# A change to a kernel

A Trainium2 kernel in Tile for eight cores. Each change is traced through the code before it is run; then its result is given, and at the end why.

## The reference

~~~python
import jax, jax.numpy as jnp
from jax import lax
import numpy as np
D_MODEL = 1024
BATCH = 1
SEQ = 1024
DEPTH = 1
CHUNK = 64
D_MIX = D_MODEL
D_HGRN = D_MIX // 2
D_CONV = D_MIX - D_HGRN
HGRN_HEAD_DIM = 128
HGRN_HEADS = D_HGRN // HGRN_HEAD_DIM
CONV_WIDTH = 3
CONV_GROUPS = 8
EPS = 1e-6
IN_COLS = 4 * D_HGRN + 4 * D_CONV
kernel_name = "hgrn2_shortconv_parallel_hybrid"
def rmsnorm(x, g):
    xf = x.astype(jnp.float32)
    y = xf * lax.rsqrt(jnp.mean(xf * xf, axis=-1, keepdims=True) + EPS)
    return (y * g.astype(jnp.float32)).astype(x.dtype)
def grouped_rmsnorm(x, g, n_groups):
    bsz, s, w = x.shape
    xf = x.astype(jnp.float32).reshape(bsz, s, n_groups, w // n_groups)
    y = xf * lax.rsqrt(jnp.mean(xf * xf, axis=-1, keepdims=True) + EPS)
    return (y.reshape(bsz, s, w) * g.astype(jnp.float32)).astype(x.dtype)
def hgrn2_chunkwise(q, log_f, k, v):
    bsz, s, h, dk = q.shape
    dv = v.shape[-1]
    nc = s // CHUNK
    def split(t):
        return t.reshape(bsz, nc, CHUNK, h, t.shape[-1]).transpose(0, 3, 1, 2, 4)
    q, log_f, k, v = (split(t).astype(jnp.float32) for t in (q, log_f, k, v))
    b = jnp.cumsum(log_f, axis=3)
    g = b[..., -1:, :]
    q_dec = q * jnp.exp(b)
    k_inv = k * jnp.exp(-b)
    k_end = k * jnp.exp(g - b)
    causal = jnp.tril(jnp.ones((CHUNK, CHUNK), dtype=bool))
    scores = jnp.einsum('bhnck,bhnsk->bhncs', q_dec, k_inv)
    scores = jnp.where(causal, scores, 0.0)
    o_intra = jnp.einsum('bhncs,bhnsv->bhncv', scores, v)
    chunk_update = jnp.einsum('bhnsk,bhnsv->bhnkv', k_end, v)
    chunk_decay = jnp.exp(g[..., 0, :])
    def step(state, inp):
        dec, upd = inp
        return dec[..., None] * state + upd, state
    s0 = jnp.zeros((bsz, h, dk, dv), jnp.float32)
    _, s_before = lax.scan(step, s0, (jnp.moveaxis(chunk_decay, 2, 0),
                                      jnp.moveaxis(chunk_update, 2, 0)))
    s_before = jnp.moveaxis(s_before, 0, 2)
    o_inter = jnp.einsum('bhnck,bhnkv->bhncv', q_dec, s_before)
    o = o_intra + o_inter
    return o.transpose(0, 2, 3, 1, 4).reshape(bsz, s, h, dv)
def causal_depthwise_conv(u, w):
    c = u.shape[-1]
    return lax.conv_general_dilated(
        u, w.astype(u.dtype)[:, None, :], window_strides=(1,),
        padding=[(CONV_WIDTH - 1, 0)],
        dimension_numbers=('NWC', 'WIO', 'NWC'), feature_group_count=c)
def setup_float32(seed: int = 0) -> dict:
    key = jax.random.key(0)
    ks = jax.random.split(key, 9)
    f32 = jnp.float32
    x = jax.random.normal(ks[0], (BATCH, SEQ, D_MODEL), f32)
    norm_gain = 1.0 + 0.02 * jax.random.normal(ks[1], (DEPTH, D_MODEL), f32)
    w_in = jax.random.normal(ks[2], (DEPTH, D_MODEL, IN_COLS), f32) * D_MODEL ** -0.5
    lb_logits = 1.0 + 0.1 * jax.random.normal(ks[3], (DEPTH + 1, D_HGRN), f32)
    conv_w = jax.random.normal(ks[4], (DEPTH, CONV_WIDTH, D_CONV), f32) * CONV_WIDTH ** -0.5
    hgrn_norm_gain = 1.0 + 0.02 * jax.random.normal(ks[5], (DEPTH, D_HGRN), f32)
    conv_norm_gain = 1.0 + 0.02 * jax.random.normal(ks[6], (DEPTH, D_CONV), f32)
    w_out = jax.random.normal(ks[7], (DEPTH, D_MIX, D_MODEL), f32) * D_MIX ** -0.5
    final_norm_gain = 1.0 + 0.02 * jax.random.normal(ks[8], (D_MODEL,), f32)
    return {"x": x, "norm_gain": norm_gain, "w_in": w_in, "lb_logits": lb_logits,
            "conv_w": conv_w, "hgrn_norm_gain": hgrn_norm_gain,
            "conv_norm_gain": conv_norm_gain, "w_out": w_out,
            "final_norm_gain": final_norm_gain}
def reference_float32(x, norm_gain, w_in, lb_logits, conv_w, hgrn_norm_gain,
              conv_norm_gain, w_out, final_norm_gain):
    bsz, s, _ = x.shape
    lower_bounds = jnp.cumsum(jax.nn.softmax(lb_logits.astype(jnp.float32), axis=0), axis=0)
    splits = [D_HGRN, 2 * D_HGRN, 3 * D_HGRN, 4 * D_HGRN,
              4 * D_HGRN + D_CONV, 4 * D_HGRN + 2 * D_CONV, 4 * D_HGRN + 3 * D_CONV]
    for l in range(DEPTH):
        h = rmsnorm(x, norm_gain[l])
        proj = jnp.einsum('bsd,dc->bsc', h, w_in[l])
        q, f_logit, i_in, z_a, u, gate_b, gate_c, z_b = jnp.split(proj, splits, axis=-1)
        lb = lower_bounds[l]
        f = lb + (1.0 - lb) * jax.nn.sigmoid(f_logit.astype(jnp.float32))
        log_f = jnp.log(f)
        k = 1.0 - f
        hs = (bsz, s, HGRN_HEADS, HGRN_HEAD_DIM)
        o_a = hgrn2_chunkwise(q.reshape(hs), log_f.reshape(hs), k.reshape(hs), i_in.reshape(hs))
        o_a = grouped_rmsnorm(o_a.reshape(bsz, s, D_HGRN).astype(x.dtype),
                              hgrn_norm_gain[l], HGRN_HEADS)
        o_a = o_a * jax.nn.silu(z_a)
        y_b = gate_b * causal_depthwise_conv(gate_c * u, conv_w[l])
        o_b = grouped_rmsnorm(y_b, conv_norm_gain[l], CONV_GROUPS) * jax.nn.silu(z_b)
        mixed = jnp.concatenate([o_a, o_b], axis=-1)
        x = x + jnp.einsum('bsc,cd->bsd', mixed, w_out[l])
    return rmsnorm(x, final_norm_gain)
_drawn_inputs = setup_float32
def setup_float32(seed=0):
    import zlib
    import numpy as np
    out = dict(_drawn_inputs(seed))
    spreads = {}
    factors = {}
    for name, (base, spread) in spreads.items():
        noise = np.random.default_rng([zlib.crc32(name.encode()), seed]).standard_normal(out[name].shape)
        drawn = base * np.exp(spread * noise) if base else spread * noise
        out[name] = __import__('jax').numpy.asarray(drawn.astype(out[name].dtype))
    for name, factor in factors.items():
        out[name] = (out[name] * factor).astype(out[name].dtype)
    return out
def setup_inputs():
    return {k: jnp.asarray(v).astype(jnp.bfloat16) for k, v in setup_float32(0).items()}
def reference(**inputs):
    out = reference_float32(**{k: v.astype(jnp.float32) for k, v in inputs.items()})
    return jax.tree.map(lambda v: v.astype(jnp.bfloat16), out)
~~~

## The kernel

This version passes the check below.

~~~python
import ml_dtypes
import numpy as np
import concourse.bass as bass
import concourse.tile as tile
from concourse import masks
from concourse import mybir
from concourse.kernels.custom_comms.operand import DstId, remote_transfer
from concourse.libnrt import (
    TRN2_NUM_CORES_PER_NODE,
    PhysicalAddress,
    get_dma_mask_from_physical,
    logical_to_physical_core_id,
)
NODE = TRN2_NUM_CORES_PER_NODE
FP = mybir.dt.float32
BF = mybir.dt.bfloat16
ACT = mybir.ActivationFunctionType
ALU = mybir.AluOpType
P = 128
T = 512
EPS = 1e-6
def input_shard_spec():
    pair = "hbm"
    return {
        "x": (None, ("core_a", "core_b"), None),
        "lb_logits": (None, pair),
        "conv_w": (None, None, pair),
        "hgrn_norm_gain": (None, pair),
        "conv_norm_gain": (None, pair),
    }
def _peer(node, lg, rank):
    src = logical_to_physical_core_id(lg, node, trn_type="TRN2")
    dst = logical_to_physical_core_id(lg - lg % 8 + rank, node, trn_type="TRN2")
    pa = PhysicalAddress.from_phys(dst)
    return DstId(rid=pa.rid, pnc=pa.pnc), get_dma_mask_from_physical(src, dst)
def _pick(mask, taken, n):
    free = [e for e in range(16) if (mask & ~taken) >> e & 1][:n]
    assert len(free) == n
    return sum(1 << e for e in free)
def kernel(tc: tile.TileContext, ins: dict, outs: list) -> None:
    nc = tc.nc
    x = ins["x"][0]
    w_in = ins["w_in"][0]
    w_out = ins["w_out"][0]
    out = outs[0][0]
    s = np.arange(P)
    tri = (s[:, None] % 64 <= s[None, :64]).astype(np.float32)
    blk = (s[:, None] // 64 == s[None, :] // 64).astype(np.float32) / 64.0
    ctab = nc.inline_tensor(np.concatenate([tri, blk], axis=1).astype(ml_dtypes.bfloat16), name="ctab")
    with (
        tc.sbuf_pool(name="sb", bufs=1) as sb,
        tc.psum_pool(name="ps", bufs=8) as ps,
    ):
        def bank(shape, dt=FP, name="bank"):
            return ps.tile(shape, dt, name=name, tag="bank")
        E = mybir.EngineType
        ms = tc.manual_schedule(engines={E.Activation, E.PE, E.DVE, E.Pool})
        ms.__enter__()
        nc.scalar.preload_act_table_set("silu_and_others")
        flat = lambda ap: ap.rearrange("p a c -> p (a c)")
        xt = []
        h_t = nc.tensor.partition_id() % 2
        xt = [sb.tile([P, 1024], BF, name=f"x{m}") for m in range(2)]
        nc.sync.dma_start(out=xt[0][:], in_=x[0:P, :])
        rows_g = sb.tile([8, P], BF, name="rows_g")
        NR = 14
        rows = sb.tile([NR, P], BF, name="rows")
        cst = sb.tile([P, 320], BF, name="cst")
        warm = sb.tile([P, T], BF, name="warm")
        nc.vector.memset(warm[:], 0.0)
        nc.scalar.dma_start(out=rows_g[:], in_=ins["norm_gain"][0].rearrange("(r c) -> r c", c=P))
        nc.scalar.dma_start(out=xt[1][:], in_=x[P : 2 * P, :])
        masks.make_identity(nc, cst[:, 0:P])
        nc.scalar.dma_start(out=rows[0:4, :], in_=ins["lb_logits"].rearrange("l (i c) -> (l i) c", c=P))
        nc.gpsimd.dma_start(out=rows[4:6, :], in_=ins["hgrn_norm_gain"].rearrange("l (i c) -> (l i) c", c=P))
        nc.gpsimd.dma_start(out=rows[6:8, :], in_=ins["conv_norm_gain"].rearrange("l (i c) -> (l i) c", c=P))
        nc.gpsimd.dma_start(out=rows[8:14, :], in_=ins["conv_w"][0].rearrange("j (i c) -> (j i) c", c=P))
        ident = cst[:, 0:128]
        tri2 = cst[:, 128:192]
        blkones = cst[:, 192:320]
        pid = nc.sync.partition_id()
        h_s = pid % 2
        col = dict(q=0, f=1, i=2, za=3, u=4, b=5, c=6, zb=7)
        w_v = w_in.rearrange("(k p) c -> p k c", p=P)
        W = {g: sb.tile([P, 8, 256], BF, name=f"w_{g}") for g in col}
        def load_w(g):
            for ks in (slice(0, 4), slice(4, 8)) if g == "f" else (slice(0, 8),):
                nc.sync.dma_start(out=W[g][:, ks, :], in_=w_v[:, ks, bass.ds(h_s * 256 + col[g] * 512, 256)])
        for g in ("f", "i", "q", "u", "c", "b", "zb", "za"):
            load_w(g)
            if g == "i":
                nc.sync.dma_start(out=cst[:, P:], in_=ctab[:, :])
        wo = sb.tile([P, 8, 1024], BF, name="wo")
        def load_wo(which):
            for n in which:
                row = ((h_s * 2 + n % 4) % 4) * P + n // 4 * 512
                nc.sync.dma_start(out=wo[:, n, :], in_=w_out[bass.ds(row, P), :])
        PK = 132
        pk_w = sb.tile([P, PK], FP, name="pk")
        s_in_w = sb.tile([P, 3, PK], FP, name="s_in")
        pk = pk_w[:].bitcast(BF)
        s_in = s_in_w[:].bitcast(BF)
        mix_in = [sb.tile([P, 2, P], BF, name=f"mix_in{i}") for i in range(2)]
        rb = sb.tile([P, 8, 1024], BF, name="rb")
        nhalf = sb.tile([P, 1], FP, name="nhalf")
        nc.gpsimd.memset(nhalf[:], -0.5)
        nc.gpsimd.memset(s_in_w[:], 0.0)
        coll = tc.collective(
            replica_groups=[list(range(8))],
            shared_outs=[s_in_w[:], mix_in[0][:], mix_in[1][:], rb[:]],
            sems=13,
        )
        cc = coll.__enter__()
        sem_s = cc.sems[0]
        sem_m = cc.sems[1:3]
        sem_o = [None] + list(cc.sems[3:10])
        sem_h = [None] + list(cc.sems[10:13])
        def arms():
            for arm in tc.SwitchCoreId([mybir.EngineType.Pool], n=4 * NODE):
                yield arm.node_id_4 & 1, arm.logical, arm.logical % 8
        ones = sb.tile([P, P], BF, name="ones")
        nc.vector.memset(ones[:], 1.0 / P)
        unit = sb.tile([P, P], BF, name="unit")
        nc.vector.memset(unit[:], 1.0)
        epst = sb.tile([P, 1], FP, name="epst")
        nc.vector.memset(epst[:], EPS)
        reset = sb.tile([P, 2, P], BF, name="reset")
        nc.vector.memset(reset[:], 1.0)
        nc.vector.memset(reset[:, :, 0:1], 0.0)
        sc = sb.tile([P, 4, P], BF, name="sc")
        nc.vector.memset(sc[:], 0.0)
        par_g = sb.tile([P, 8], FP, name="par_g")
        par = sb.tile([P, NR], FP, name="par")
        gain_a = lambda i: par[:, 4 + i : 5 + i]
        gain_b = lambda i: par[:, 6 + i : 7 + i]
        cw = lambda j, i: par[:, 8 + 2 * j + i : 9 + 2 * j + i]
        lbd = sb.tile([P, 5, 2], FP, name="lbd")
        fa = lambda i: lbd[:, 2, i : i + 1]
        fb = lambda i: lbd[:, 3, i : i + 1]
        nfb = lambda i: lbd[:, 4, i : i + 1]
        hT = sb.tile([P, 8, 256], BF, name="hT")
        ss = sb.tile([P, 4], FP, name="ss")
        rs = sb.tile([P, 2], FP, name="rs")
        diag = [sb.tile([P, P], BF, name=f"diag{m}") for m in range(2)]
        junk = [sb.tile([P, 1024], BF, name=f"junk{m}") for m in range(2)]
        wb = bank([P, T])
        for _ in range(3):
            nc.tensor.matmul(wb[:], warm[:, 0:P], warm[:], start=True, stop=True)
        def stat(m, cut):
            nc.scalar.activation(
                junk[m][:, 0:cut], xt[m][:, 0:cut], ACT.Square, scale=1.0 / 32, accum_out=ss[:, m : m + 1])
            if cut < 1024:
                nc.vector.scalar_tensor_tensor(
                    junk[m][:, cut:], xt[m][:, cut:], 1.0 / 1024, xt[m][:, cut:], ALU.mult, ALU.mult,
                    accum_out=ss[:, m + 2 : m + 3])
        def root(m, cut):
            c = ss[:, m : m + 1]
            if cut < 1024:
                nc.vector.tensor_scalar(c, c, ss[:, m + 2 : m + 3], EPS, ALU.add, ALU.add)
            else:
                nc.gpsimd.tensor_tensor(c, c, epst[:], ALU.add)
            nc.gpsimd.tensor_tensor(rs[:, m : m + 1], c, nhalf[:], ALU.pow)
        pp = bank([P, 8], BF)
        def trans(m):
            for k in range(8):
                if m == 0 and k == 4:
                    nc.tensor.transpose(pp[:, 0:8], rows_g[:], cst[0:8, 0:8])
                nc.tensor.matmul(
                    tp[2 * m + k // 4][:, k % 4, :], xt[m][:, k * P : (k + 1) * P], ident, start=True, stop=True)
        def evac_dve(m, k, n):
            nc.vector.tensor_tensor(
                hT[:, k : k + n, m * P : (m + 1) * P], tp[2 * m + k // 4][:, k % 4 : k % 4 + n, :],
                par_g[:, k : k + n].unsqueeze(2).to_broadcast([P, n, P]), ALU.mult)
        def evac_act(m, k):
            nc.scalar.activation(
                hT[:, k, m * P : (m + 1) * P], tp[2 * m + k // 4][:, k % 4, :], ACT.Copy, scale=par_g[:, k : k + 1])
        th = sb.tile([P, T], FP, name="th")
        lf = sb.tile([P, T], FP, name="lf")
        kk = sb.tile([P, T], FP, name="kk")
        b = sb.tile([P, 4, P], FP, name="b")
        be = sb.tile([P, 4, P], FP, name="be")
        enb = sb.tile([P, T], FP, name="enb")
        eb = sb.tile([P, 4, P], FP, name="eb")
        kinv = sb.tile([P, T], BF, name="kinv")
        rsb = sb.tile([P, 256], BF, name="rsb")
        tp = [bank([P, 4, P]) for _ in range(4)]
        pp2 = bank([P, NR], BF)
        CUT = 640
        stat(0, CUT)
        trans(0)
        root(0, CUT)
        nc.vector.tensor_copy(par_g[:], pp[:, 0:8])
        evac_dve(0, 0, 4)
        stat(1, 1024)
        trans(1)
        evac_dve(0, 4, 4)
        root(1, 1024)
        for k in (6, 7):
            evac_act(1, k)
        evac_dve(1, 0, 4)
        evac_dve(1, 4, 2)
        for m in range(2):
            nc.scalar.activation(diag[m][:], ident, ACT.Copy, scale=rs[:, m : m + 1])
        def raw(k):
            return hT[:, k, :]
        def full(k):
            return hn[:, k, :]
        def proj(acc, g, i, rhs, ks=range(8)):
            for k in ks:
                nc.tensor.matmul(acc, W[g][:, k, i * P : (i + 1) * P], rhs(k), start=(k == 0), stop=(k == 7))
        rs_ps = bank([P, 256])
        f_ps = [bank([P, 256]) for _ in range(2)]
        def f_part(m, i, ks=(0, 1, 2, 3, 6, 4, 5, 7)):
            t_ = slice(m * P, (m + 1) * P)
            for k in ks:
                nc.tensor.matmul(
                    f_ps[i][:, t_], W["f"][:, k, i * P : (i + 1) * P], hT[:, k, t_], start=(k == 0), stop=(k == 7))
        for ks in (range(4), range(4, 8)):
            for i in range(2):
                f_part(0, i, ks)
        f_part(1, 0)
        for m in range(2):
            nc.tensor.matmul(rs_ps[:, m * P : (m + 1) * P], unit[:], diag[m][:], start=True, stop=True)
        nc.tensor.transpose(pp2[:], rows[:], cst[0:NR, 0:NR])
        nc.vector.tensor_copy(par[:], pp2[:])
        nc.vector.tensor_sub(lbd[:, 0, :], par[:, 0:2], par[:, 2:4])
        f_part(1, 1)
        nc.scalar.copy(rsb[:], rs_ps[:])
        nc.scalar.activation(lbd[:, 1, :], lbd[:, 0, :], ACT.Tanh, scale=0.5)
        v_ps = bank([P, 2, 256])
        for m in range(2):
            for k in range(8):
                nc.tensor.matmul(v_ps[:, m, :], hT[:, k, m * P : (m + 1) * P], W["i"][:, k, :], start=(k == 0), stop=(k == 7))
        for i in range(2):
            sl = slice(i * 256, (i + 1) * 256)
            nc.vector.tensor_tensor(th[:, sl], f_ps[i][:], rsb[:], ALU.mult)
            nc.scalar.activation(th[:, sl], th[:, sl], ACT.Tanh, scale=0.5)
            if i == 0:
                nc.vector.tensor_scalar(lbd[:, 2, :], lbd[:, 1, :], 0.25, 0.75, ALU.mult, ALU.add)
                nc.vector.tensor_scalar(lbd[:, 3, :], lbd[:, 1, :], -0.25, 0.25, ALU.mult, ALU.add)
                nc.vector.tensor_scalar(lbd[:, 4, :], lbd[:, 1, :], 0.25, -0.25, ALU.mult, ALU.add)
        xr = sb.tile([P, 1024], BF, name="xr")
        fg = sb.tile([P, 1024], BF, name="fg")
        hn = sb.tile([P, 8, 256], BF, name="hn")
        zero = sb.tile([P, 1], FP, name="zero")
        nc.gpsimd.memset(zero[:], 0.0)
        nc.gpsimd.memset(pk_w[:], 0.0)
        rs2 = sb.tile([P, 256], BF, name="rs2")
        nc.gpsimd.tensor_tensor(rs2[:], rsb[:], rsb[:], ALU.mult)
        for k in range(8):
            nc.gpsimd.tensor_tensor(hn[:, k, :], hT[:, k, :], rsb[:], ALU.mult)
        over_heads = lambda row: row.unsqueeze(1).to_broadcast([P, 2, 256])
        heads = lambda ap: ap.rearrange("p (i t) -> p i t", i=2)
        nc.scalar.preload_act_table_set("natural_log_exp_and_others")
        halves = [(slice(i * 256, (i + 1) * 256), slice(2 * i, 2 * i + 2)) for i in range(2)]
        for i, (sl, s2) in enumerate(halves):
            nc.scalar.activation(lf[:, sl], th[:, sl], ACT.Ln, bias=fa(i), scale=fb(i))
            nc.vector.tensor_scalar(kk[:, sl], th[:, sl], nfb(i), fb(i), ALU.mult, ALU.add)
        dcw = sb.tile([P, 6, P], BF, name="dcw")
        for j in range(3):
            for i in range(2):
                nc.vector.tensor_scalar(dcw[:, 2 * j + i, :], ident, cw(j, i), None, ALU.mult)
        v = sb.tile([P, 2, 256], BF, name="v")
        def save_v(m):
            nc.scalar.activation(v[:, m, :], v_ps[:, m, :], ACT.Copy, scale=rs[:, m : m + 1])
        q_ps = bank([P, 2, 256])
        for i in range(2):
            proj(q_ps[:, i, :], "q", i, raw)
        for sl, s2 in halves:
            nc.vector.tensor_tensor_scan(flat(b[:, s2, :]), flat(reset[:]), lf[:, sl], 0.0, ALU.mult, ALU.add)
            nc.vector.tensor_tensor(be[:, s2, :], b[:, s2, :], b[:, s2, 63:64].to_broadcast([P, 2, P]), ALU.subtract)
        for i, (sl, s2) in enumerate(halves):
            save_v(i)
            nc.scalar.activation(enb[:, sl], flat(be[:, s2, :]), ACT.Exp, scale=-1.0)
            nc.vector.tensor_mul(kinv[:, sl], kk[:, sl], enb[:, sl])
        nc.scalar.activation(flat(eb[:]), flat(be[:]), ACT.Exp)
        e63 = sb.tile([P, 4], FP, name="e63")
        nc.scalar.activation(e63[:], b[:, :, 63], ACT.Exp)
        u_p = bank([P, 2, 256])
        for i in range(2):
            proj(u_p[:, i, :], "u", i, raw)
        c_p = bank([P, 2, 256])
        proj(c_p[:, 0, :], "c", 0, raw, range(2))
        kT_ps = bank([P, 4, P], BF)
        for n in range(4):
            nc.tensor.transpose(kT_ps[:, n, :], kinv[:, n * P : (n + 1) * P], ident)
        proj(c_p[:, 0, :], "c", 0, raw, range(2, 8))
        proj(c_p[:, 1, :], "c", 1, raw, range(1))
        kT = sb.tile([P, 4, P], BF, name="kT")
        nc.scalar.copy(kT[:], kT_ps[:])
        us = sb.tile([P, 2, 256], BF, name="us")
        ebr = sb.tile([P, 2, 256], FP, name="ebr")
        nc.gpsimd.tensor_tensor(ebr[:], heads(flat(eb[:])), over_heads(rsb[:]), ALU.mult)
        G = sb.tile([P, 2], FP, name="G")
        nc.vector.tensor_mul(G[:], eb[:, 0::2, 127], e63[:, 1::2])
        GE = sb.tile([P, 2], FP, name="GE")
        nc.gpsimd.tensor_tensor(GE[:], G[:], eb[:, 1::2, 127], ALU.mult)
        nc.vector.tensor_tensor(us[:], u_p[:], over_heads(rs2[:]), ALU.mult)
        up = bank([P, 4, P])
        for n in range(4):
            nc.tensor.matmul(up[:, n, :], kT[:, n, :], v[:, n % 2, n // 2 * P : (n // 2 + 1) * P], start=True, stop=True)
        proj(c_p[:, 1, :], "c", 1, raw, range(1, 8))
        ue = sb.tile([P, 2, P], FP, name="ue")
        X = sb.tile([P, 2, P], BF, name="X")
        nc.vector.tensor_tensor(ue[:], up[:, 1::2, :], eb[:, 1::2, 127:128].to_broadcast([P, 2, P]), ALU.mult)
        pf = sb.tile([P, 4], FP, name="pf")
        nc.gpsimd.tensor_copy(pf[:, 0::2], e63[:, 0::2])
        nc.gpsimd.tensor_tensor(pf[:, 1::2], e63[:, 0::2], G[:], ALU.mult)
        nc.gpsimd.tensor_tensor(pk_w[:, 130:132], pf[:, 1::2], eb[:, 1::2, 127], ALU.mult)
        for i in range(2):
            nc.vector.scalar_tensor_tensor(
                pk[:, i * P : (i + 1) * P], up[:, 2 * i, :], GE[:, i : i + 1], ue[:, i, :], ALU.mult, ALU.add)
        nc.vector.tensor_mul(pk[:, 256:260].rearrange("p (i c) -> p i c", i=2), c_p[:, :, 254:], us[:, :, 254:])
        for i in range(2):
            nc.scalar.activation(X[:, i, :], up[:, 2 * i, :], ACT.Copy, scale=G[:, i : i + 1])
        qd = sb.tile([P, 4, P], BF, name="qd")
        nc.vector.tensor_mul(heads(flat(qd[:])), q_ps[:], ebr[:])
        for node, lg, r in arms():
            tr, taken = [], 0
            for d in (1, 2, 3):
                dst, mask = _peer(node, lg, (r + 2 * d) % 8)
                mk = _pick(mask, taken, 4)
                taken |= mk
                tr.append(remote_transfer(
                    dst_ids=[dst], dma_engine_mask=mk, remote_sem=sem_s.sem,
                    src=pk_w[:] if r + 2 * d < 8 else zero[:], dst=s_in_w[:, d - 1, :] if r + 2 * d < 8 else s_in_w[:, d - 1, 0:1]))
            cc.remote_dma_fused(tr)
        nc.gpsimd.memset(xr[:, 0:1], 0.0)
        nc.sync.dma_start(out=xr[:], in_=x[bass.ds(h_s * P, P), :])
        load_wo([4, 5, 0, 1])
        nc.sync.dma_start(out=fg[:], in_=ins["final_norm_gain"][None, :].to_broadcast([P, 1024]))
        load_wo([6, 7, 2, 3])
        cc.wait_inc(sem_s, 12, acquire=[s_in_w[:]])
        b_p = bank([P, 2, 256])
        proj(b_p[:, 0, :], "b", 0, full)
        proj(b_p[:, 1, :], "b", 1, full, range(2))
        sd_ps = bank([P, 4, 64])
        sf_ps = bank([64, 4, 64])
        for n in range(4):
            lo, hi = kinv[:, n * P : n * P + 64], kinv[:, n * P + 64 : (n + 1) * P]
            nc.tensor.matmul(sd_ps[0:64, n, :], lo, qd[:, n, 0:64], start=True, stop=True)
            nc.tensor.matmul(sd_ps[64:128, n, :], hi, qd[:, n, 64:], start=True, stop=True)
            nc.tensor.matmul(sf_ps[:, n, :], lo, qd[:, n, 64:], start=True, stop=True)
        nc.scalar.copy(sc[0:64, :, 64:], sf_ps[:])
        qf = sb.tile([P, 4, P], BF, name="qf")
        nc.gpsimd.tensor_tensor(qf[:], qd[:], pf[:].unsqueeze(2).to_broadcast([P, 4, P]), ALU.mult)
        cu = sb.tile([P, 2, 258], BF, name="cu")
        nc.vector.tensor_mul(cu[:, :, 2:], c_p[:], us[:])
        for lo in (0, 64):
            part = slice(lo, lo + 64)
            nc.vector.tensor_tensor(
                sc[part, :, part], sd_ps[part], tri2[part].unsqueeze(1).to_broadcast([64, 4, 64]), ALU.mult)
        nc.vector.tensor_copy(cu[:, :, 0:2], s_in[:, 0, 256:260].rearrange("p (i c) -> p i c", i=2))
        sums = [sb.tile([P, 2, P], BF, name=f"sums{j}") for j in range(2)]
        for j in range(2):
            for i in range(2):
                c = slice(i * P, (i + 1) * P)
                nc.vector.scalar_tensor_tensor(
                    sums[j][:, i, :], sums[0][:, i, :] if j else s_in[:, 2, c],
                    s_in_w[:, 1 - j, 130 + i : 131 + i], s_in[:, 1 - j, c],
                    ALU.mult, ALU.add)
        t_b = bank([P, 12])
        t_p = [t_b[:, 0:4].rearrange("p (a c) -> p a c", c=1), t_b[:, 4:12].rearrange("p (a c) -> p a c", c=2)]
        y_ps = bank([P, 2, 256])
        zb_p = [bank([P, 256]) for _ in range(2)]
        o_ps = bank([P, T])
        r_b = bank([P, 4, P])
        za_p = bank([P, 2, 256])
        r_p = [bank([P, 4, P]), r_b]
        proj(b_p[:, 1, :], "b", 1, full, range(2, 8))
        bs = sb.tile([P, 2, 256], FP, name="bs")
        nc.scalar.copy(bs[:], b_p[:])
        proj(zb_p[0][:], "zb", 0, full, range(2))
        for i in range(2):
            for j in range(3):
                nc.tensor.matmul(y_ps[:, i, :], dcw[:, 2 * j + i, :], cu[:, i, j : j + 256], start=(j == 0), stop=(j == 2))
        yb = sb.tile([P, T], BF, name="yb")
        nc.vector.tensor_mul(heads(yb[:]), y_ps[:], bs[:])
        sq_b = sb.tile([P, T], BF, name="sq_b")
        nc.vector.tensor_mul(sq_b[:], yb[:], yb[:])
        blkc = lambda n: slice(n * P, (n + 1) * P)
        for n in range(4):
            nc.tensor.matmul(
                o_ps[:, blkc(n)], v[:, n % 2, n // 2 * P : (n // 2 + 1) * P], sc[:, n, :], start=(n == 0), stop=False, skip_group_check=True)
        for i in range(2):
            nc.tensor.matmul(o_ps[:, blkc(2 * i + 1)], X[:, i, :], qd[:, 2 * i + 1, :], start=False, stop=False, skip_group_check=True)
        for i in range(2):
            nc.tensor.matmul(
                o_ps[:, i * 256 : (i + 1) * 256], sums[1][:, i, :], flat(qf[:, 2 * i : 2 * i + 2, :]),
                start=False, stop=(i == 1), skip_group_check=True)
        sq_a = sb.tile([P, T], BF, name="sq_a")
        nc.scalar.activation(sq_a[:], o_ps[:], ACT.Square)
        lt = sb.tile([P, 12], FP, name="lt")
        rt = sb.tile([P, 4, 2], BF, name="rt")
        rw = [sb.tile([P, 4, g, P // g], BF, name=f"rw{g}") for g in (1, 2)]
        og = sb.tile([P, T], FP, name="og")
        def means(ab):
            sq, col_ = ((sq_a, ones[:, 0:1]) if ab == 0 else (sq_b, blkones[:, 0:P:64]))
            for n in range(4):
                nc.tensor.matmul(t_p[ab][:, n, :], sq[:, blkc(n)], col_, start=True, stop=True)
        def spread(ab):
            for n in range(4):
                nc.tensor.matmul(
                    r_p[ab][:, n, :], flat(rw[ab][:, n]), ident, start=(n == 0), stop=(n == 3), skip_group_check=True)
        cols = [slice(0, 320), slice(320, 672), slice(672, 896), slice(896, 1024)]
        acc = [o_ps[:, 0:320], flat(r_p[0][:])[:, 0:352], y_ps[:, 1, 0:224]]
        def residual(copy, n):
            copy(acc[n], xr[:, cols[n]])
        on = [sb.tile([P, T], BF, name=f"on{ab}") for ab in range(2)]
        def on1(i):
            c = halves[i][0]
            nc.vector.scalar_tensor_tensor(on[1][:, c], yb[:, c], gain_b(i), flat(r_p[1][:])[:, c], ALU.mult, ALU.mult)
        for i in range(2):
            nc.vector.tensor_scalar(og[:, i * 256 : (i + 1) * 256], o_ps[:, i * 256 : (i + 1) * 256], gain_a(i), None, ALU.mult)
        proj(zb_p[0][:], "zb", 0, full, range(2, 8))
        proj(zb_p[1][:], "zb", 1, full, range(1))
        means(1)
        means(0)
        nc.scalar.activation(lt[:], t_b[:], ACT.Ln, bias=epst[:])
        nc.scalar.activation(rt[:], lt[:, 4:12].rearrange("p (a c) -> p a c", c=2), ACT.Exp, scale=-0.5)
        nc.scalar.activation(
            rw[0][:, :, 0, :], lt[:, 0:4].unsqueeze(2).to_broadcast([P, 4, P]), ACT.Exp, scale=-0.5)
        nc.scalar.preload_act_table_set("silu_and_others")
        nc.vector.tensor_copy(rw[1][:], rt[:].unsqueeze(3).to_broadcast([P, 4, 2, 64]))
        residual(nc.vector.tensor_copy, 2)
        residual(nc.vector.tensor_copy, 0)
        proj(zb_p[1][:], "zb", 1, full, range(1, 8))
        proj(za_p[:, 0, :], "za", 0, full, range(2))
        spread(1)
        spread(0)
        on1(0)
        on1(1)
        nc.vector.tensor_mul(on[0][:], og[:], flat(r_p[0][:]))
        proj(za_p[:, 0, :], "za", 0, full, range(2, 8))
        proj(za_p[:, 1, :], "za", 1, full)
        sz = [sb.tile([P, T], BF, name=f"sz{ab}") for ab in range(2)]
        mix = [sb.tile([P, T], BF, name=f"mix{ab}") for ab in range(2)]
        for ab in (1, 0):
            for i in range(2):
                sl = halves[i][0]
                nc.scalar.activation(sz[ab][:, sl], (za_p[:, i, :], zb_p[i][:])[ab], ACT.Silu)
                nc.vector.tensor_mul(mix[ab][:, sl], on[ab][:, sl], sz[ab][:, sl])
            if ab:
                residual(nc.scalar.copy, 1)
        for node, lg, r in arms():
            dst, mask = _peer(node, lg, r ^ 1)
            for ab in (1, 0):
                tr, taken = [], 0
                for i in range(2):
                    mk = _pick(mask, taken, 8)
                    taken |= mk
                    c0 = i * 256 + (1 - r % 2) * P
                    tr.append(remote_transfer(
                        dst_ids=[dst], dma_engine_mask=mk, remote_sem=sem_m[ab].sem,
                        src=mix[ab][:, c0 : c0 + P], dst=mix_in[ab][:, i, :]))
                cc.remote_dma_fused(tr)
        nc.scalar.preload_act_table_set("natural_log_exp_and_others")
        pid_a = nc.scalar.partition_id()
        for ab in (1, 0):
            cc.wait_inc(sem_m[ab], 16, acquire=[mix_in[ab][:]])
        y = sb.tile([P, 1024], BF, name="y")
        yss = sb.tile([P, 9], FP, name="yss")
        yj = sb.tile([P, 1024], BF, name="yj")
        yo = sb.tile([P, 1024], BF, name="yo")
        acc.append(bank([P, 128])[:])
        nc.tensor.matmul(acc[3], ident, xr[:, cols[3]], start=True, stop=False, skip_group_check=True)
        def add_rows(lhsT, n):
            for a, c in zip(acc, cols):
                nc.tensor.matmul(a, lhsT, wo[:, n, c], start=False, stop=False, skip_group_check=True)
        for ab in (1, 0):
            for i in range(2):
                add_rows(mix[ab][:, bass.ds(h_t * P + i * 256, P)], 4 * ab + i)
        for n, (a, c) in enumerate(zip(acc, cols)):
            for ab in (1, 0):
                for i in range(2):
                    nc.tensor.matmul(
                        a, mix_in[ab][:, i, :], wo[:, 4 * ab + 2 + i, c], start=False, stop=(ab == 0 and i == 1), skip_group_check=True)
            nc.scalar.activation(yj[:, c], a, ACT.Square, scale=1.0 / 32, accum_out=yss[:, n : n + 1])
            nc.vector.tensor_tensor(y[:, c], a, fg[:, c], ALU.mult)
            if n < 3:
                nc.gpsimd.tensor_tensor(yss[:, 4 + n : 5 + n], yss[:, n : n + 1], yss[:, 3 + n : 4 + n] if n else epst[:], ALU.add)
        nc.scalar.activation(yss[:, 7:8], yss[:, 3:4], ACT.Ln, bias=yss[:, 6:7])
        nc.scalar.activation(yss[:, 8:9], yss[:, 7:8], ACT.Exp, scale=-0.5)
        lr = [slice(0, 512), slice(512, 1024)]
        for c in lr:
            nc.vector.tensor_scalar(yo[:, c], y[:, c], yss[:, 8:9], None, ALU.mult)
        ms.__exit__(None, None, None)
        via = {6: 3, 7: 5}
        back = {3: 6, 5: 7}
        for node, lg, r in arms():
            if r == 0:
                for k in (1, 2, 3):
                    for c, sem in zip(lr, (sem_h[k], sem_o[k])):
                        cc.wait_inc(sem, 16, acquire=[rb[:, k, c]])
                for k in range(4, 8):
                    cc.wait_inc(sem_o[k], 16 if k == 6 else 8, acquire=[rb[:, k, :]])
            else:
                def send(to, n, src, slot, sem):
                    dst, mask = _peer(node, lg, to)
                    cc.remote_dma_fused([remote_transfer(
                        dst_ids=[dst], dma_engine_mask=_pick(mask, 0, n), remote_sem=sem.sem, src=src, dst=slot)])
                if r < 4:
                    for c, sem in zip(lr, (sem_h[r], sem_o[r])):
                        send(0, 16, yo[:, c], rb[:, r, c], sem)
                else:
                    send(via.get(r, 0), 16 if r == 7 else 8, yo[:], rb[:, r, :], sem_o[r])
                if r in back:
                    k = back[r]
                    cc.wait_inc(sem_o[k], 8 if r == 3 else 16, acquire=[rb[:, k, :]])
                    send(0, 16 if r == 3 else 8, rb[:, k, :], rb[:, k, :], sem_o[k])
        coll.__exit__(None, None, None)
        def store(eng, idx, k, c, src):
            eng.dma_start(out=out[k * P : (k + 1) * P, c], in_=src, cond=(idx == 0))
        full_row = slice(0, 1024)
        sp, act = (nc.sync, pid), (nc.scalar, pid_a)
        store(*sp, 0, lr[0], yo[:, lr[0]])
        store(*act, 0, lr[1], yo[:, lr[1]])
        for q, k, n in ((sp, 1, 0), (act, 1, 1), (sp, 2, 0), (act, 3, 0), (sp, 4, 2), (act, 2, 1), (sp, 3, 1), (act, 5, 2), (sp, 6, 2), (act, 7, 2)):
            c = (lr + [full_row])[n]
            store(*q, k, c, rb[:, k, c])
~~~

## The check

Each version is built for the chip and then run in the instruction-level simulator with its race detector on. The run must end, and the outputs must be finite and agree with the reference within bounds. A version can fail by a data race, a semaphore race, a deadlock, NaN or inf, wrong values, a read of memory that it has not written, or a refusal by the build. The simulator fills memory that was never written with NaN and refuses most reads of bytes that still belong to an earlier tile. Tile gives a tile its slot at its first write; tiles of one tag take their slots in the order in which the code first writes them, while other ready work may be reordered; a deadlock over slots is found when the kernel is built.

## Change 1, to the kernel above

~~~diff
--- before.py
+++ after.py
@@ -256,8 +256,8 @@
         for i, (sl, s2) in enumerate(halves):
             nc.scalar.activation(lf[:, sl], th[:, sl], ACT.Ln, bias=fa(i), scale=fb(i))
             nc.vector.tensor_scalar(kk[:, sl], th[:, sl], nfb(i), fb(i), ALU.mult, ALU.add)
-        dcw = sb.tile([P, 6, P], BF, name="dcw")
-        for j in range(3):
+        dcw = sb.tile([P, 4, P], BF, name="dcw")
+        for j in range(2):
             for i in range(2):
                 nc.vector.tensor_scalar(dcw[:, 2 * j + i, :], ident, cw(j, i), None, ALU.mult)
         v = sb.tile([P, 2, 256], BF, name="v")
@@ -341,11 +341,16 @@
             nc.tensor.matmul(sd_ps[0:64, n, :], lo, qd[:, n, 0:64], start=True, stop=True)
             nc.tensor.matmul(sd_ps[64:128, n, :], hi, qd[:, n, 64:], start=True, stop=True)
             nc.tensor.matmul(sf_ps[:, n, :], lo, qd[:, n, 64:], start=True, stop=True)
-        nc.scalar.copy(sc[0:64, :, 64:], sf_ps[:])
         qf = sb.tile([P, 4, P], BF, name="qf")
         nc.gpsimd.tensor_tensor(qf[:], qd[:], pf[:].unsqueeze(2).to_broadcast([P, 4, P]), ALU.mult)
         cu = sb.tile([P, 2, 258], BF, name="cu")
         nc.vector.tensor_mul(cu[:, :, 2:], c_p[:], us[:])
+        t_b = bank([P, 12])
+        t_p = [t_b[:, 0:4].rearrange("p (a c) -> p a c", c=1), t_b[:, 4:12].rearrange("p (a c) -> p a c", c=2)]
+        y_ps = bank([P, 2, 256])
+        for i in range(2):
+            nc.scalar.activation(y_ps[:, i, :], cu[:, i, 2:], ACT.Copy, scale=cw(2, i))
+        nc.scalar.copy(sc[0:64, :, 64:], sf_ps[:])
         for lo in (0, 64):
             part = slice(lo, lo + 64)
             nc.vector.tensor_tensor(
@@ -359,9 +364,6 @@
                     sums[j][:, i, :], sums[0][:, i, :] if j else s_in[:, 2, c],
                     s_in_w[:, 1 - j, 130 + i : 131 + i], s_in[:, 1 - j, c],
                     ALU.mult, ALU.add)
-        t_b = bank([P, 12])
-        t_p = [t_b[:, 0:4].rearrange("p (a c) -> p a c", c=1), t_b[:, 4:12].rearrange("p (a c) -> p a c", c=2)]
-        y_ps = bank([P, 2, 256])
         zb_p = [bank([P, 256]) for _ in range(2)]
         o_ps = bank([P, T])
         r_b = bank([P, 4, P])
@@ -372,8 +374,9 @@
         nc.scalar.copy(bs[:], b_p[:])
         proj(zb_p[0][:], "zb", 0, full, range(2))
         for i in range(2):
-            for j in range(3):
-                nc.tensor.matmul(y_ps[:, i, :], dcw[:, 2 * j + i, :], cu[:, i, j : j + 256], start=(j == 0), stop=(j == 2))
+            for j in range(2):
+                nc.tensor.matmul(
+                    y_ps[:, i, :], dcw[:, 2 * j + i, :], cu[:, i, j : j + 256], start=False, stop=(j == 1), skip_group_check=True)
         yb = sb.tile([P, T], BF, name="yb")
         nc.vector.tensor_mul(heads(yb[:]), y_ps[:], bs[:])
         sq_b = sb.tile([P, T], BF, name="sq_b")
~~~

### Trace

1. Hunks in order.
   - `dcw` shrinks from six [P, P] blocks to four, and its loop covers taps 0 and 1 only.
   - The `sf_ps` copy into `sc` moves later on ScalarE. `t_b`, `t_p` and `y_ps` are created earlier. Two ScalarE activations write `cu[:, i, 2:]` times `cw(2, i)` into `y_ps[:, i, :]`.
   - The old creation lines go.
   - The convolution keeps j = 0, 1, with `start=False`, `stop=(j == 1)` and `skip_group_check=True`.

2. Are the `dcw` indices still inside the tile? `2 * j + i` runs 0, 1, 2, 3 in both writer and reader, and the tile has four blocks. `cw(2, i)` is `par[:, 12 + i : 13 + i]`, so columns 12 and 13 of 14, written by `nc.vector.tensor_copy(par[:], pp2[:])`. In bounds and written.

3. Is the arithmetic of the split right? Tap 2 formerly read `cu[:, i, 2 : 258]`, which equals `cu[:, i, 2:]`, 256 columns. Output column t should be tap 2 in the seed plus taps 0 and 1 from PE. The sum is right provided that PE adds to the seed.

4. Are the new operands legal and ordered? ScalarE may write PSUM in a 4-byte dtype, and `y_ps` is FP. The source `cu[:, :, 2:]` is written by the preceding `nc.vector.tensor_mul(cu[:, :, 2:], c_p[:], us[:])`. The halo `cu[:, :, 0:2]` comes later from `s_in`, before the convolution, and the seed does not read it. Tile orders the ScalarE writes before the PE writes to the same tile, so no bank conflict follows.

5. Could moving the `sf_ps` copy make a cycle? The seed waits for `cu`, hence for `c_p` and `us`, both issued before it. Nothing on that path needs the copy into `sc[0:64, :, 64:]`. That copy is needed first by the `o_ps` matmuls, later. No cycle there.

6. Which slot does `y_ps` get? First writes of tag `bank`:
   - 1–8: `wb`, `tp[0]`, `pp` (at k == 4), `tp[1]`, `tp[2]`, `tp[3]`, `f_ps[0]`, `f_ps[1]`.
   - 9–16: `rs_ps`, `pp2`, `v_ps`, `q_ps`, `u_p`, `c_p`, `kT_ps`, `up`.
   - 17–20: `b_p`, `sd_ps`, `sf_ps`, and now `y_ps`; `t_b` is written only in `means`.

   If slots are reused in turn, number 20 takes the slot of number 12, `q_ps`, whose last reader is the `qd` multiply on VectorE, earlier than `cu`. So the slot frees without help from later work, and no slot deadlock appears.

7. What are the written bits in that bank when the convolution begins? The Trainium skill's PSUM page states that ScalarE writes neither set nor clear them, and that a matmul without the first flag adds where the bit is set and overwrites where it is clear. The convolution now has no `start=True`, so the bits are those left by the earlier tenant.
   `proj(q_ps[:, i, :], "q", i, raw)` runs i = 0 with `start=(k == 0)`: bits set on columns 0–255. Then i = 1, k = 0 starts again: the same page says that this clears the whole 2 KiB bank on the written quadrants, so columns 0–255 become clear and 256–511 set. k = 1..7 keep that state.

8. Running the convolution by hand. i = 0, j = 0: columns 0–255 have clear bits, so tap 0 overwrites the ScalarE seed. j = 1 adds tap 1. The final `y_ps[:, 0, :]` has no tap 2. i = 1: bits set, so j = 0 and j = 1 add to the seed correctly. Half of the convolution channels lose their current-token tap.

9. Does this depend on the exact slot? The choice of slot is not printed, so other earlier tenants are tested. `v_ps`, `u_p`, `c_p` and `rs_ps` also start a second group in the upper half. `up` and `sd_ps` start one per block, leaving only late columns. `kT_ps` and `pp2` are BF transposes, which clear the bank and set no bits on their outputs. Only `wb` started once over all 512 columns, and it is the oldest slot, likely retaken by `rs_ps`. Almost every choice leaves columns 0–255 clear.

10. Do the later seeds suffer? `residual(nc.vector.tensor_copy, 2)` seeds `y_ps[:, 1, 0:224]`, whose bits the i = 1 matmuls set in either state. `o_ps` starts once at n == 0 and fills all four blocks afterwards. Those close.

11. Ranking: the lost tap in step 8 is met on any ordinary slot order and raises no error. `yb`, then the grouped norm and `on[1]`, carry finite but badly altered values into `w_out`. No race, cycle or refusal was found ahead of it. The forecast is wrong values.

Verdict before the run: it gives wrong values (chance of passing: 5 in 100).

### Result

The version gave wrong values.

~~~text
AssertionError: relative error 1.608057e-01 > 2e-2
assert 0.16080566042662886 < 0.02
~~~

## Trying a fix

Steps 7 and 8 found it: the 1.608057e-01 against 2e-2 fits tap 2 lost for i = 0. The `start=False` convolution needs set bits across `y_ps`; one zero matmul over all 512 columns, before the ScalarE seed, supplies them whichever tile held the slot.

~~~diff
--- before.py
+++ after.py
@@ -349,4 +349,5 @@
         t_p = [t_b[:, 0:4].rearrange("p (a c) -> p a c", c=1), t_b[:, 4:12].rearrange("p (a c) -> p a c", c=2)]
         y_ps = bank([P, 2, 256])
+        nc.tensor.matmul(flat(y_ps[:]), warm[:, 0:P], warm[:], start=True, stop=True)
         for i in range(2):
             nc.scalar.activation(y_ps[:, i, :], cu[:, i, 2:], ACT.Copy, scale=cw(2, i))
~~~

The zero matmul sets the bits of all 512 columns, the two activations then replace its zeros with tap 2, and taps 0 and 1 add in both halves. `warm` is written once and stays zero. The first write of `y_ps` moves to PE but stays number 20, after the `qd` multiply that `sd_ps` already needs, so a slot cycle is unlikely. What remains is some later ordering fault hidden by the wrong values. Chance of passing: 92 in 100.

The patched version passed the check.

The pass confirms that bits set over all 512 columns let both halves add to the seed; it does not show which tile held the slot before. The patch cures the fault and keeps the whole change. It adds one PE matmul, and the seed now waits for it. The patched version was not run on a chip.

## Why change 1 failed

The Trainium skill's PSUM page gives the rule: ScalarE writes leave the written bits alone, a start clears the bits of the whole 2 KiB bank on the written quadrants, and a matmul without start overwrites where the bit is clear. Before the change `start=(j == 0)` protected the convolution, which had no seed. A chip would be harmed under a slot assignment that leaves the same bits clear, by the page's measured behaviour; not run.

The trace in hindsight. The forecast was right. Step 7 decided it with the written-bit rule, and step 8 drew the consequence. Step 6's conditional "takes the slot of number 12, `q_ps`" stays a guess about the allocator: the runs do not name the tenant, and `u_p`, number 13, would leave the same columns clear. Step 9 is false in "`v_ps`, `u_p`, `c_p` and `rs_ps` also start a second group in the upper half": `rs_ps` is [P, 256], and its second start covers columns 128–255, leaving 0–127 and 256–511 clear. Its "Only `wb` started once" is false as well: `for _ in range(3)` starts it three times, each over all 512 columns. Nor does `sd_ps` fit "leaving only late columns": it is [P, 4, 64], so its last block is columns 192–255, which lie in the lower half of `y_ps`. That the run reached the comparison settles the doubt about a cycle (steps 5 and 6). The patched version keeps the order of the seed, the halo and the convolution, so the check found no fault in the ordering of step 4 either.

To carry over. When a change seeds a PSUM accumulation from ScalarE or VectorE and drops the first matmul's start, either look for a started matmul that sets the bits of all the seeded columns before the seed, as in the patch, or find the bank's possible previous tenants and replay their starts column by column, since a later group's start leaves the earlier group's columns clear and the seed there is overwritten.
